# A change to a kernel

A Trainium2 kernel in raw Bass. Each change is traced through the code before it is run; then its result is given, and at the end why.

## The inputs

From the reference program:

~~~python
D_MODEL = 2048
BATCH = 1
SEQ = 512
DEPTH = 1
DEC_BATCH = 8
DEC_SEQ = 4
PAST_LEN = 2048
PAGE_SIZE = 128
MIX_WIDTH = D_MODEL
NSA_HEAD_DIM = 64
NSA_HEADS = (3 * MIX_WIDTH // 4) // NSA_HEAD_DIM
NSA_KV_HEADS = 4
NSA_GROUP = NSA_HEADS // NSA_KV_HEADS
CMP_STRIDE = 16
CMP_LEN = 2 * CMP_STRIDE
SEL_LEN = 64
SEL_TOP_N = 16
NSA_WINDOW = 512
DIL_HEAD_DIM = 128
DIL_CONFIGS = ((128, 1), (512, 4), (2048, 16))
DIL_GROUPS = len(DIL_CONFIGS)
DIL_HEADS = (MIX_WIDTH // 4) // DIL_HEAD_DIM
N_ATT_HEADS = NSA_HEADS + DIL_GROUPS * DIL_HEADS
NUM_BUCKETS = 32
MAX_DISTANCE = 128
N_EXPERT_GROUPS = 4
EXPERTS_PER_GROUP = 4
N_EXPERTS = N_EXPERT_GROUPS * EXPERTS_PER_GROUP
TOP_K_EXPERT = 2
D_EXPERT = D_MODEL // 8
Q_BLOCK = 128
ALPHA = (2 * DEPTH) ** 0.25
BETA = (8 * DEPTH) ** -0.25
IN_Q_NSA = NSA_HEADS * NSA_HEAD_DIM
IN_KV_NSA = 6 * NSA_KV_HEADS * NSA_HEAD_DIM
IN_GATE = NSA_HEADS * 3
IN_DIL = DIL_GROUPS * DIL_HEADS * DIL_HEAD_DIM
NEG = -1e30
TINY = 1e-30
~~~

The reference program's inputs, by name, type and shape:

~~~text
x_prompt: float32 [1, 512, 2048]
x_sample: float32 [8, 4, 2048]
cache_nsa: float32 [1, 160, 128, 4, 4, 64]
cache_nsa_win: float32 [1, 8, 512, 2, 4, 64]
cache_dil0: float32 [1, 8, 128, 2, 4, 128]
cache_dil1: float32 [1, 8, 512, 2, 4, 128]
cache_dil2: float32 [1, 8, 2048, 2, 4, 128]
page_table: int32 [8, 16]
c_prompt: float32 [1, 2048]
c_sample: float32 [8, 2048]
rel_bias: float32 [32, 36]
w_ada: float32 [1, 2048, 12288]
b_ada: float32 [1, 12288]
w_in: float32 [1, 2048, 7752]
cmp_pool: float32 [1, 2, 32, 4]
w_o: float32 [1, 2048, 2048]
ln_g: float32 [1, 2, 2048]
ln_b: float32 [1, 2, 2048]
w_router_group: float32 [1, 2048, 4]
b_router_group: float32 [1, 4]
w_router_expert: float32 [1, 2048, 16]
b_router_expert: float32 [1, 16]
w_gate_up: float32 [1, 16, 2048, 512]
w_down: float32 [1, 16, 256, 2048]
~~~

## The kernel

This version passes the check below. Parts that the changes do not touch are left out, as marked.

~~~python
import math
from contextlib import ExitStack
import numpy as np
import concourse.bass as bass
from concourse import mybir
F32 = mybir.dt.float32
U32 = mybir.dt.uint32
I32 = mybir.dt.int32
ALU = mybir.AluOpType
ACT = mybir.ActivationFunctionType
AX = mybir.AxisListType
P = 128
D = 2048
KT = D // P
SEQ = 512
DB, DS = 8, 4
NS = DB * DS
TOK = SEQ + NS
TT = [(t * P, min(P, TOK - t * P)) for t in range((TOK + P - 1) // P)]
NTT = len(TT)
PAST = 2048
PAGE = 128
N_PAGES = PAST // PAGE
HD, NH, KV, G = 64, 24, 4, 6
DHD, DH, NG = 128, 4, 3
DIL = ((128, 1), (512, 4), (2048, 16))
NBKT = 32
C_Q = 0
C_KV = NH * HD
C_GATE = C_KV + 6 * KV * HD
# ... lines 31 to 33 left out
COLS = C_DV + NG * DH * DHD
BLK = 512
# ... lines 36 to 39 left out
ADA_FIRST = 2
NGT = NE + NX
ALPHA = 2 ** 0.25
NEG = -1e30
# ... lines 44 to 46 left out
R_NSA = 1023
W_NSA = 896
R_DIL = 383
# ... lines 50 to 92 left out
    forced = np.isin(blk, (0, 31, 32)).astype(np.float32)
# ... lines 94 to 96 left out
    for g, (_, dil) in enumerate(DIL):
# ... lines 98 to 121 left out
class Prog:
    def __init__(self, nc, ins, outs):
        self.nc, self.i, self.o = nc, ins, outs
        self.ctx = ExitStack()
        self.phase = None
        self.ring = self.sb("ring", [P, 4, 8, BLK])
        self.xt = self.sb("xt", [P, KT, TOK])
        self.ident = self.sb("ident_sb", [P, P])
# ... lines 130 to 132 left out
        self.ring_used = self.sem("ring_used")
# ... lines 134 to 138 left out
        self.banks = [self.ctx.enter_context(nc.psum_tensor(f"bank{i}", [P, 512], F32)) for i in range(8)]
        self.proj = nc.dram_tensor("proj", [TOK, COLS], F32).ap()
        self.modd = nc.dram_tensor("modd", [9, 4 * D], F32).ap()
        self.mods = nc.dram_tensor("mods", [NS, 4 * D], F32).ap()
        self.od = nc.dram_tensor("od", [NG, SEQ, DH, 130], F32).ap()
# ... lines 144 to 146 left out
        self.rowd = nc.dram_tensor("rowd_d", [NG * DH, R_DIL], F32).ap()
        self.rown = nc.dram_tensor("rown_d", [NH, R_NSA + 1], F32).ap()
        self.tabd = nc.dram_tensor("tabd", [NG * DH, P * R_DIL + P], F32)
    def sb(self, name, shape, dt=F32, ctx=None):
        return (ctx or self.ctx).enter_context(self.nc.sbuf_tensor(name, shape, dt))
    def sem(self, name, ctx=None):
        sem = self.nc.alloc_semaphore(name)
        if ctx is not None:
            if self.phase is not ctx:
                self.phase, own = ctx, []
                self.own = own
                ctx.callback(self.nc.all_engine_barrier)
                ctx.callback(lambda: self.nc.clear_and_free_semaphores(own))
            self.own.append(sem)
        return sem
    def load_half(self, eng, slot, w, row0, col0, width=BLK, wait=None):
        if wait is not None:
            eng.wait_ge(self.ring_used, wait)
        src = w[row0:row0 + 8 * P, bass.ds(col0, width)].rearrange("(t p) c -> p t c", p=P)
        eng.dma_start(self.ring[:, slot, :, 0:width], src).then_inc(self.ring_full[slot], 16)
def load_ada(R, eng, w_ada, b, kp, slot, wait):
    if wait is not None:
        eng.wait_ge(R.ring_used, wait)
    src = w_ada[2 * kp * P:2 * (kp + 1) * P, bass.ds(b * D, D)].rearrange("(t p) c -> p t c", p=P)
    eng.dma_start(R.ring[:, slot, :, :].rearrange("p (t k) c -> p t (k c)", t=2), src).then_inc(R.ring_full[slot], 16)
def ada_product(pe, R, ct, bank, kp, slot):
    for t in range(2):
        for j in range(4):
# ... lines 175 to 181 stand in the diff
    mod, ct = M["mod"], M["ct"]
    with ExitStack() as ctx:
        cs = R.sb("cs", [9, D], ctx=ctx)
# ... lines 185 to 190 stand in the diff
        id_in = R.sem("id_in", ctx)
        x_in = [R.sem(f"x_in{s}", ctx) for s in range(2)]
# ... lines 193 to 197 left out
        mod_done = R.sem("mod_done", ctx)
        modT_ps = R.sem("modT_ps", ctx)
# ... lines 200 to 216 stand in the diff
            for t, (t0, n) in enumerate(TT):
                if t >= 2:
# ... lines 219 to 224 stand in the diff
                eng.dma_start(mod[32 * j:32 * j + 9, :, :], src.to_broadcast([9, 6, BLK])).then_inc(b_in, 16)
        @block.scalar
        def _(act):
            act.wait_ge(c_in, 32)
            act.activation(cs[:, :], cs[:, :], ACT.Silu).then_inc(silu_done, 1)
            for t, (t0, n) in enumerate(TT):
                for j in range(4):
                    u = 4 * t + j
                    act.wait_ge(xT_ps, u + 1)
                    act.activation(R.xt[:, 4 * j:4 * j + 4, t0:t0 + n],
                                   ps_x[u % 2][:, 0:4 * n].rearrange("p (k n) -> p k n", n=n), ACT.Copy).then_inc(xT_done, 1)
        @block.tensor
        def _(pe):
            pe.wait_ge(silu_done, 1)
            pe.wait_ge(id_in, 16)
            for k in range(KT):
                last = pe.transpose(ps_mod[0][:, 9 * k:9 * k + 9], cs[:, k * P:(k + 1) * P], R.ident[0:9, 0:9])
            last.then_inc(ct_ps, 1)
            pe.wait_ge(ct_ready, 1)
            def x_transposes(t, j):
# ... lines 245 to 248 left out
                if u >= 2:
                    pe.wait_ge(xT_done, u - 1)
# ... lines 251 to 257 stand in the diff
                    t, j = (n - 2) // 2, 2 * ((n - 2) % 2)
                    x_transposes(t, j)
                    x_transposes(t, j + 1)
            pe.wait_ge(mod_done, NB)
            pe.wait_ge(xT_done, 4 * NTT)
            for u in range(CB):
                last = pe.transpose(ps_x[u // 4][:, (u % 4) * P:(u % 4 + 1) * P], mod[:, u // 4, (u % 4) * P:(u % 4 + 1) * P], R.ident[:, :])
# ... lines 265 to 279 stand in the diff
            def cols_of(b):
                return modt[:, b * KT:(b + 1) * KT, :].rearrange("p (j c) r -> p j c r", j=4)
# ... lines 282 to 285 left out
            for k in range(KT):
                dve.tensor_scalar(R.xt[:, k, 0:SEQ], R.xt[:, k, 0:SEQ], modt[:, KT + k, 0:1], modt[:, k, 0:1],
                                  ALU.mult, ALU.add)
            for w in range(2):
                dve.tensor_copy(sc_s[:, w, :, :].rearrange("p k (b q) -> p k b q", q=DS),
                                modt[:, w * KT:(w + 1) * KT, 1:9].unsqueeze(3).to_broadcast([P, KT, DB, DS])).then_inc(sc_done, 1)
            xs = R.xt[:, :, SEQ:TOK]
# ... lines 293 to 307 left out
def phase_proj(R, M, w_ada, w_in, first, begin, beside):
    nc = R.nc
    NB = 6 - ADA_FIRST
    mod, ct = M["mod"], M["ct"]
    with ExitStack() as ctx:
# ... lines 313 to 315 left out
        mod_done = R.sem("proj_mod_done", ctx)
# ... lines 317 to 319 left out
        block = ctx.enter_context(nc.Block())
# ... lines 321 to 370 left out
        def _(act):
            def body(b, r, width):
                it = 4 * b + r
                act.wait_ge(stage_free, it + 1)
                for t, (t0, n) in enumerate(TT):
                    w_ = width
                    if t < NTT - 1:
                        act.wait_ge(done, (NTT - 1) * it + t + 1)
                    else:
                        act.wait_ge(R.ring_used, 4 * (first + it) + 2)
                        n, w_ = P, width // 4
                    act.activation(stage[0:n, r % 2, t, 0:w_], R.banks[t][0:n, 0:w_], ACT.Copy).then_inc(evac, 1)
            rounds(act, body)
        @block.vector
        def _(dve):
            with dve.Fori(0, NB) as b:
                dve.wait_ge(R.ring_used, 4 * first + 16 * b + 16)
                cols = mod[:, bass.ds(b + ADA_FIRST, 1), :].rearrange("p a c -> p (a c)")
                dve.tensor_tensor(cols, mod_bank[0][:, :], cols, ALU.add).then_inc(mod_done, 1)
        @block.gpsimd
        def _(eng):
            def body(b, r, width):
                it = 4 * b + r
                for t, (t0, n) in enumerate(TT):
                    eng.wait_ge(evac, NTT * it + t + 1 + NTT)
                    out = stored[(r % 2) * NTT + t]
                    if t == NTT - 1:
                        store_quarters(eng, R.proj, stage[:, r % 2, t, :], it, width, out)
                        break
                    eng.dma_start(R.proj[t0:t0 + n, bass.ds(it * BLK, width)], stage[0:n, r % 2, t, 0:width]).then_inc(out, 16)
# ... lines 401 to 406 left out
            rounds(eng, body)
            eng.wait_ge(mod_done, NB + 1)
# ... lines 409 to 417 stand in the diff
        ws_set = R.sem("ws_set", ctx)
        ws_ps = R.sem("ws_ps", ctx)
        tbl = R.sb("tbl", [NBKT + 1, 36], ctx=ctx)
        ohn = R.sb("ohn", [NBKT + 1, R_NSA], ctx=ctx)
        ohd = R.sb("ohd", [NBKT + 1, NG * R_DIL], ctx=ctx)
        neg_set = R.sem("neg_set", ctx)
        tbl_in = R.sem("tbl_in", ctx)
# ... lines 425 to 427 left out
        block = ctx.enter_context(nc.Block())
        B = R.banks
        @block.sync
        def _(eng):
            eng.dma_start(ohn[:, :], I["oh_nsa"]).then_inc(in_oh, 16)
            eng.dma_start(ohd[:, :], I["oh_dil"]).then_inc(in_oh, 16)
# ... lines 434 to 444 stand in the diff
            pe.wait_ge(pool_in, 48)
            for m in range(9):
                last = pe.matmul(B[5][:, 8 * m:8 * m + 8], oj[:, m * P:(m + 1) * P], pool[:, :], start=True, stop=True)
            last.then_inc(ws_ps, 1)
            pe.wait_ge(tbl_in, 16)
            pe.wait_ge(in_oh, 32)
            pe.matmul(B[0][0:NH, 0:512], tbl[:, 0:NH], ohn[:, 0:512], start=True, stop=True).then_inc(rows_ps, 1)
            pe.matmul(B[1][0:NH, 0:511], tbl[:, 0:NH], ohn[:, 512:1023], start=True, stop=True).then_inc(rows_ps, 1)
            for g in range(NG):
                pe.matmul(B[2 + g][0:DH, 0:R_DIL], tbl[:, NH + g * DH:NH + (g + 1) * DH],
                          ohd[:, g * R_DIL:(g + 1) * R_DIL], start=True, stop=True).then_inc(rows_ps, 1)
        @block.vector
        def _(dve):
            for n, (dst, src) in enumerate([(rown[:, 0:512], B[0][0:NH, 0:512]), (rown[:, 512:1023], B[1][0:NH, 0:511])]
# ... lines 459 to 464 stand in the diff
def spread_bias_rows(R, rown, rowd, eng):
    eng.dma_start(R.rown[:, 0:R_NSA], rown[:, :]).then_inc(R.tab_out, 16)
    eng.dma_start(R.rowd.rearrange("(g h) r -> h g r", g=NG), rowd[:, :, :]).then_inc(R.tab_out, 16)
def spread_dil_rows(R, eng):
    eng.wait_ge(R.tab_out, 32)
    eng.dma_start(R.tabd.ap()[:, 0:P * R_DIL].rearrange("h (p r) -> h p r", p=P),
                  R.rowd.unsqueeze(1).to_broadcast([NG * DH, P, R_DIL])).then_inc(R.tab_out, 16)
def toeplitz(table, row, r, width):
    return table.ap()[row, P - 1:P - 1 + P * (r - 1)].rearrange("(p r) -> p r", r=r - 1)[:, 0:width]
def hankel(rows, row, width):
    at = rows[row, 0:width]
    return bass.AP(at.tensor, at.offset, [[1, P], [1, width]])
def phase_nsa_prompt(R, W, w_o):
    nc, I = R.nc, R.i
    NPAIR = NH // 2
# ... lines 480 to 482 left out
    ROW = ((0, None), (3, 0), (3, 1), (2, 0), (2, 1), (1, None))
    with ExitStack() as ctx:
        ring = R.ring[:, :, :, :].rearrange("p a b c -> p (a b c)")
# ... lines 486 to 507 left out
        block = ctx.enter_context(nc.Block())
# ... lines 509 to 837 left out
    I, O = R.i, R.o
# ... lines 839 to 855 left out
    for g, (win, _) in enumerate(DIL):
        keep = min(win, SEQ)
        for kv, c0 in enumerate((C_DK, C_DV)):
# ... lines 859 to 865 left out
        block = ctx.enter_context(nc.Block())
        @block.gpsimd
        def _(eng):
            eng.wait_ge(R.copied, 16 * R.copies)
def phase_dil_prompt(R):
    nc, I = R.nc, R.i
# ... lines 872 to 886 left out
        block = ctx.enter_context(nc.Block())
# ... lines 888 to 1031 left out
def merge_weights(dve, m, lse, w, tot, ready, wait_act, chain):
# ... lines 1033 to 1042 left out
        ins = dve.tensor_tensor(w[:, g], lse[:, g], tot, ALU.subtract)
# ... lines 1044 to 1048 left out
    for g in range(NG):
        ins = dve.tensor_tensor(w[:, g], w[:, g], tot, ALU.mult)
    link(ins)
    return step[0]
def phase_dil_merge(R):
    nc = R.nc
    with ExitStack() as ctx:
# ... lines 1056 to 1061 left out
        block = ctx.enter_context(nc.Block())
        @block.sync
        def _(eng):
            for g in range(NG):
                eng.dma_start(oc[:, g, :, :].rearrange("p (i h) c -> p i (h c)", i=4),
                              R.od[g].rearrange("(i p) h c -> p i (h c)", p=P)).then_inc(s["in"], 16)
        @block.tensor
        def _(pe):
            pe.wait_ge(s["dve"], 2)
            for h in range(DH):
                for i in range(4):
                    last = pe.transpose(R.banks[h][:, i * P:(i + 1) * P], acc[:, i * DH + h, :], R.ident[:, :])
                last.then_inc(s["out"], 1)
        @block.scalar
        def _(act):
            act.wait_ge(s["in"], 48)
            act.activation(lse[:, :, :], oc[:, :, :, 129], ACT.Ln).then_inc(s["act"], 1)
            act.wait_ge(s["dve"], 1)
            act.activation(w[:, :, :], w[:, :, :], ACT.Exp).then_inc(s["act"], 1)
            for h in (1, 3):
                act.wait_ge(s["out"], h + 1)
                act.activation(R.xt[:, 12 + h, 0:SEQ], R.banks[h][:, :], ACT.Copy)
        @block.vector
        def _(dve):
            n = merge_weights(dve, oc[:, :, :, 128], lse[:, :, :], w[:, :, :], tot[:, :], s["dve"],
                              lambda k: dve.wait_ge(s["act"], k), s["chain"])
            for g in range(NG):
                ins = dve.tensor_tensor(oc[:, g, :, 0:DHD], oc[:, g, :, 0:DHD], w[:, g, :].unsqueeze(2).to_broadcast([P, 16, DHD]), ALU.mult)
            ins.then_inc(s["chain"], 1)
            dve.wait_ge(s["chain"], n + 1)
            dve.tensor_tensor(acc[:, :, :], oc[:, 0, :, 0:DHD], oc[:, 1, :, 0:DHD], ALU.add).then_inc(s["chain"], 1)
            dve.wait_ge(s["chain"], n + 2)
            dve.tensor_tensor(acc[:, :, :], acc[:, :, :], oc[:, 2, :, 0:DHD], ALU.add).then_inc(s["dve"], 1)
            for h in (0, 2):
                dve.wait_ge(s["out"], h + 1)
                dve.tensor_copy(R.xt[:, 12 + h, 0:SEQ], R.banks[h][:, :])
S_SEL, S_SNEW, S_WIN, S_WNEW, S_CMP = 0, PAST, PAST + NS, PAST + NS + 512, PAST + 2 * NS + 512
S_COLS = S_CMP + P
B_SEL, B_WIN, B_CMP, B_NEW = 0, PAST, PAST + 512, PAST + 512 + P
B_COLS = B_NEW + NS + 28
def phase_nsa_sample(R):
    nc, I = R.nc, R.i
    with ExitStack() as ctx:
        ring = R.ring[:, :, :, :].rearrange("p a b c -> p (a b c)")
        xt = R.xt[:, :, :].rearrange("p a b -> p (a b)")
        at = [0]
        def in_xt(n):
            at[0] += n
            assert at[0] <= KT * TOK
# ... lines 1111 to 1117 stand in the diff
        small = R.sb("small", [P, 512], ctx=ctx)
        kts = [in_xt(1024).rearrange("p (a c) -> p a c", a=2) for _ in range(2)]
        win = [in_xt(2048).rearrange("p (j c) -> p j c", j=4) for _ in range(2)]
        pts = [in_xt(512) for _ in range(2)]
        qbd = R.sb("qbd", [P, 2, P], ctx=ctx)
# ... lines 1123 to 1225 stand in the diff
        b0, kt_b, s_b, sm, pt_b = B[0], B[1:3], B[3:5], B[5], B[6:8]
        width = lambda k: P - 1 if CK[k] == "cmp" else 512
        PT = [("cmp", S_CMP, P - 1), ("win", S_WIN, 512), ("winn", S_WNEW, NS)] + \
             [(f"sel{c}", 512 * c, 512) for c in range(4)] + [("seln", S_SNEW, NS)]
        with nc.Block() as block:
            @block.gpsimd
            def _(eng):
                def gather(it, bb):
                    nb = 2 * it + bb
                    eng.wait_ge(s["pg_free"], nb + CR)
                    eng.tensor_copy(idx[:, bb, :], idx_all[:, bass.ds(16 * nb, 16)]).then_inc(s["idx_slot"], 1)
                    eng.wait_ge(s["idx_slot"], nb + 1)
                    eng.tensor_tensor(spare[:, 0:1], neg1, neg1, ALU.add)
                    for g in range(N_PAGES):
# ... lines 1240 to 1250 stand in the diff
                        eng.wait_ge(s["pg_free"], nb + CR)
                        eng.dma_start(win[bb].rearrange("p j c -> p (j c)"),
                                      I["cache_nsa_win"][0, bass.ds(nb, 1)].rearrange("b (p j) k h d -> p (b j k h d)", j=4)).then_inc(s[f"win_in{bb}"], 16)
            @block.tensor
            def _(pe):
                def compress(it, bb):
# ... lines 1257 to 1260 left out
                    def pooled(g, c, k, first):
                        r0, n = 32 * c, 31 if c == 3 else 32
                        w0 = 120 - 8 * g + r0
                        return pe.matmul(b0[r0:r0 + n, 64 * k:64 * k + 64], ws[:, k, w0:w0 + n], pages[bb][:, g, 64 * k:64 * k + 64],
# ... lines 1265 to 1307 left out
                def transpose_p(it, bb, x):
                    r = 8 * (2 * it + bb) + x
                    name, c0, n = PT[x]
# ... lines 1311 to 1320 left out
                def values(it, bb, x, first, end):
                    r = 8 * (2 * it + bb) + x
                    name, c0, n = PT[x]
# ... lines 1324 to 1339 left out
                def before(it, bb):
# ... lines 1341 to 1351 left out
                    pe.matmul(sm[:, 64:97], pts[0][0:P - 1, 0:P], overlap[0:P - 1, :], start=True, stop=True)
                    values(it, bb, 0, True, True).then_inc(s["small_ps"], 1)
# ... lines 1354 to 1360 stand in the diff
                    scores(it, bb, 5)
                    transpose_p(it, bb, 1)
# ... lines 1363 to 1365 left out
                    values(it, bb, 2, False, True).then_inc(s["small_ps"], 1)
                def after(it, bb):
                    nb = 2 * it + bb
                    transpose_p(it, bb, 3)
                    for x in range(3, 8):
                        if x < 7:
                            transpose_p(it, bb, x + 1)
                        if x == 3:
# ... lines 1374 to 1379 stand in the diff
                with pe.Fori(0, DB // 2 - 1) as it:
                    before(it, 0)
# ... lines 1382 to 1395 left out
                last.then_inc(s["o_out"], 1)
            def turned(b, par):
                rows = slice(64 * (b % 2), 64 * (b % 2) + 64)
                src = kt_b[0][rows, (b // 2) * P:(b // 2 + 1) * P].rearrange("p (k r) -> p k r", k=KV)[:, :, 0:24]
                src = src.rearrange("p k (g a q) -> p k g a q", a=2, q=DS)[:, :, :, par, :]
                dst = R.nsaT[64 * par:64 * par + 64, :, 4 * b:4 * b + 4].rearrange("p (k g) q -> p k g q", k=KV)
                return dst, src
            @block.scalar
            def _(act):
                def keys_evac(it, bb, k):
# ... lines 1406 to 1408 left out
                    for pr in range(2):
                        ins = act.activation(kts[k % 2][:, pr, 0:width(k)], kt_b[pr][:, 0:width(k)], ACT.Copy)
                    ins.then_inc(s["kt_ready"], 1)
                def exps(it, bb, which):
                    c0, n = ((S_CMP, P - 1), (S_WIN, 512 + NS), (S_SEL, PAST + NS))[which]
# ... lines 1414 to 1416 left out
                def p_evac(it, bb, x):
                    name, c0, n = PT[x]
# ... lines 1419 to 1425 left out
                def before(it, bb):
                    nb = 2 * it + bb
                    act.wait_ge(s["s_ps"], done(6 * nb - 1))
                    act.activation(qbd[:, :, :], qbd_all[:, bass.ds(nb, 1), :, :].rearrange("p b a r -> p (b a) r"), ACT.Copy).then_inc(s["qbd_ready"], 1)
# ... lines 1430 to 1439 left out
                    exps(it, bb, 2)
# ... lines 1441 to 1447 stand in the diff
                    after(it, 0)
# ... lines 1449 to 1457 left out
                act.wait_ge(s["o_out"], 1)
                for b in range(0, DB, 2):
                    for par in range(2):
                        dst, src = turned(b, par)
                        act.activation(dst, src, ACT.Copy)
            @block.vector
            def _(dve):
# ... lines 1465 to 1494 left out
                def before(it, bb):
# ... lines 1496 to 1509 left out
                    dve.tensor_tensor(imp2, sm[:, 128:161], forced[:, 0:33], ALU.mult).then_inc(s["small_read"], 1)
# ... lines 1511 to 1513 left out
                    dve.wait_ge(s["small_ps"], done(5 * nb + 2))
                    nbias = bias[:, bass.ds(B_NEW + 28 - 4 * nb, NS)]
                    dve.tensor_tensor(e[:, S_SNEW:S_SNEW + NS], sm[:, 0:NS], nbias, ALU.add)
                    dve.tensor_tensor(e[:, S_WNEW:S_WNEW + NS], sm[:, NS:2 * NS], nbias, ALU.add).then_inc(s["small_read"], 1)
# ... lines 1518 to 1521 left out
                    dve.tensor_tensor(sel, sel, bmask[:, 0:32].unsqueeze(2).to_broadcast([P, 32, 64]), ALU.add)
# ... lines 1523 to 1525 left out
                    dve.wait_ge(s["small_ps"], done(5 * nb + 3))
                    dve.scalar_tensor_tensor(ob, sm[:, 256:320], c, ob, ALU.mult, ALU.add).then_inc(s["small_read"], 1)
                def after(it, bb):
                    nb = 2 * it + bb
                    c = coef(it, bb, 2, 1)
                    dve.wait_ge(s["small_ps"], done(5 * nb + 4))
                    ob = o_all[:, bass.ds(nb, 1), :].rearrange("p a d -> p (a d)")
                    dve.scalar_tensor_tensor(ob, sm[:, 256:320], c, ob, ALU.mult, ALU.add).then_inc(s["small_read"], 1)
                    dve.wait_ge(s["small_read"], done(5 * nb + 4))
                    dve.sem_inc(s["pg_free"], 1)
# ... lines 1536 to 1541 stand in the diff
                        after(it, bb)
                dve.wait_ge(s["o_out"], 1)
                for b in range(1, DB, 2):
                    for par in range(2):
                        dst, src = turned(b, par)
                        dve.tensor_copy(dst, src)
def phase_dil_sample(R):
    nc, I = R.nc, R.i
# ... lines 1550 to 1553 left out
    with ExitStack() as ctx:
        xt = R.xt[:, :, :].rearrange("p a b -> p (a b)")
        sd = xt[0:NS, 0:4608].rearrange("p (x g c) -> p x g c", x=3, g=NG)
        oh = xt[0:33, 4608:4608 + NG * DS * 160].rearrange("p (g q c) -> p g q c", g=NG, q=DS)
        rows = [R.ring[:, :, :, :].rearrange("p a b c -> p (a b c)")[:, 4608 * n:4608 * n + 4608].rearrange("p (t c) -> p t c", t=9) for n in range(3)]
# ... lines 1559 to 1567 left out
        bias = R.sb("biasd", [P, NG, 160], ctx=ctx)
        bmask = R.sb("bmaskd", [P, NS], ctx=ctx)
        pick = R.sb("pickd", [P, DB, DH, DS], ctx=ctx)
        tbl = R.sb("tbld", [33, 36], ctx=ctx)
        tblq = xt[0:33, 6912:6912 + NG * DS * P].rearrange("p (g q c) -> p g q c", g=NG, q=DS)
# ... lines 1573 to 1578 left out
        B = R.banks
        block = ctx.enter_context(nc.Block())
        bank_T, bank_S, bank_O, bank_n, bank_x = B[0:2], B[2], B[4:6], B[6], B[7]
        @block.sync
        def _(eng):
            for n in range(2 * DB):
                kv, b = n // DB, n % DB
                if n >= NSLOT:
                    m = n - NSLOT
                    if m < DB:
                        eng.wait_ge(s["T_ps"], NT * (m + 1))
                    else:
                        eng.wait_ge(s["o_ps"], m - DB + 1)
                for g, (win, dil) in enumerate(DIL):
                    src = I[f"cache_dil{g}"][0, b, :, kv].rearrange("r h d -> r (h d)").rearrange("(m j) c -> m j c", j=dil)
                    t0, w = (0, 1) if g == 0 else (1 + 4 * (g - 1), 4)
                    eng.dma_start(rows[n % NSLOT][:, t0:t0 + w, :], src[:, 0:w, :]).then_inc(ld[n % NSLOT], 16)
# ... lines 1596 to 1711 left out
                    dve.tensor_copy(dst, src).then_inc(s["setup"], 1)
            dve.wait_ge(s["ps"], 1)
            dve.tensor_scalar(qT[:, :, :, :].rearrange("p g h t -> p (g h t)"), B[0][:, 0:384], DHD ** -0.5, None, ALU.mult).then_inc(s["setup"], 1)
            dve.tensor_copy(knT[:, :, :, :].rearrange("p g h t -> p (g h t)"), B[1][:, 0:384]).then_inc(s["setup"], 1)
# ... lines 1716 to 1733 left out
            dve.tensor_copy(bias[:, :, :].rearrange("p g c -> p (g c)"), B[3][:, 0:480]).then_inc(s["setup"], 1)
            dve.wait_ge(s["setup"], NG * DS + 3)
            nb = bias[:, :, P:160]
            dve.tensor_tensor(nb, nb, bmask[:, :].unsqueeze(1).to_broadcast([P, NG, NS]), ALU.add).then_inc(s["setup"], 1)
# ... lines 1738 to 1783 left out
    nc, I = R.nc, R.i
    NB = D // BLK
# ... lines 1786 to 1802 left out
        block = ctx.enter_context(nc.Block())
# ... lines 1804 to 1806 left out
        rows = {"g": 0, "sh": 1, "sc": 2}
# ... lines 1808 to 2041 left out
        def _(eng):
            begin(eng)
# ... lines 2044 to 2051 left out
    for n, src in (("lng", "ln_g"), ("lnb", "ln_b")):
# ... lines 2053 to 2057 left out
    nc, I = R.nc, R.i
    NB = D // BLK
# ... lines 2060 to 2062 left out
        ring = R.ring[:, :, :, :].rearrange("p a b c -> p (a b c)")
# ... lines 2064 to 2076 left out
        block = ctx.enter_context(nc.Block())
# ... lines 2078 to 2126 left out
        def _(pe):
            pe.wait_ge(s["s_mean"], 1)
            pe.matmul(R.banks[7][:, 0:2], avg[:, :], mv[:, 4, :], start=True, stop=True).then_inc(s["s_mean_ps"], 1)
            pe.wait_ge(s["s_var"], 1)
            pe.matmul(R.banks[7][:, 2:4], avg[:, :], spread[:, 2:4], start=True, stop=True).then_inc(s["s_var_ps"], 1)
# ... lines 2132 to 2198 left out
    nc, I = R.nc, R.i
# ... lines 2200 to 2206 left out
        before = R.sb("before_sb", [P, P], ctx=ctx)
# ... lines 2208 to 2214 left out
        oh = R.sb("rt_oh", [P, 2, NTT, 16], ctx=ctx)
# ... lines 2216 to 2223 left out
        pr, pe_, pt, pq, pc = (R.sb(f"rt_p{i}", [P, NP], ctx=ctx) for i in range(5))
# ... lines 2225 to 2229 left out
        block = ctx.enter_context(nc.Block())
        @block.sync
        def _(eng):
            eng.dma_start(wr[:, :, 0:4], I["w_router_group"][0].rearrange("(k p) c -> p k c", p=P)).then_inc(s["in"], 16)
            eng.dma_start(wr[:, :, 4:20], I["w_router_expert"][0].rearrange("(k p) c -> p k c", p=P)).then_inc(s["in"], 16)
            eng.dma_start(br[:, 0:4], I["b_router_group"].to_broadcast([P, 4])).then_inc(s["in"], 16)
            eng.dma_start(br[:, 4:20], I["b_router_expert"].to_broadcast([P, 16])).then_inc(s["in"], 16)
            eng.dma_start(first[:, :], I["first"]).then_inc(s["in"], 16)
            eng.dma_start(before[:, :], I["before"]).then_inc(s["in"], 16)
            eng.dma_start(real[:, :], I["real"]).then_inc(s["in"], 16)
            eng.dma_start(pair_no[:, :], I["pair_no"]).then_inc(s["in"], 16)
            eng.dma_start(steps[:, :], I["steps"]).then_inc(s["in"], 16)
        @block.gpsimd
        def _(eng):
            eng.memset(ones[:, :], 1.0).then_inc(s["ones"], 1)
# ... lines 2245 to 2261 left out
        def _(act):
            act.wait_ge(s["to_exp"], 1)
            act.activation(t4[:, :, :], t4[:, :, :], ACT.Exp).then_inc(s["exp"], 1)
            act.wait_ge(s["to_exp"], 2)
            act.activation(m3[:, :], m3[:, :], ACT.Exp).then_inc(s["exp"], 1)
# ... lines 2267 to 2396 left out
        block = ctx.enter_context(nc.Block())
        B = R.banks
# ... lines 2399 to 2526 left out
def build(nc, ins, outs):
    R = Prog(nc, ins, outs)
    w_in, w_o, w_gu, w_dn = ins["w_in"][0], ins["w_o"][0], ins["w_gate_up"][0], ins["w_down"][0]
# ... lines 2530 to 2535 left out
    with R.ctx:
# ... lines 2537 to 2539 left out
        def late_copies(eng):
            copy_new_rows(R, eng)
# ... lines 2542 to 2555 stand in the diff
            W = {"tab_view": lambda h: hankel(R.rown, h, W_NSA)}
            phase_nsa_prompt(R, W, w_o)
        phase_wo_norm(R, w_o, wo_at, load_gu, late_copies)
        with ExitStack() as c:
            W = {"gw": R.sb("gw", [P, 2, NTT], ctx=c), "own": R.sb("own", [P, 2, NGT], U32, ctx=c), "whose": R.sb("whose", [P, NX], I32, ctx=c)}
# ... lines 2561 to 2567 left out
def kernel(**inputs):
# ... lines 2569 to 2573 left out
    arrays, ins = {}, {}
    for name, a in {**inputs, **shape_tables()}.items():
        a = _np.ascontiguousarray(a)
        arrays[f"in_{name}"] = a
        ins[name] = nc.dram_tensor(f"in_{name}", a.shape, _mybir.dt.from_np(a.dtype), kind="ExternalInput").ap()
# ... lines 2579 to 2582 left out
~~~

## The check

Each version is built for the chip and then run in the instruction-level simulator with its race detector on. The run must end, and the outputs must be finite and agree with the reference within bounds. A version can fail by a data race, a semaphore race, a deadlock, NaN or inf, wrong values, a read of memory that it has not written, or a refusal by the build. The simulator fills memory that was never written with NaN and refuses most reads of bytes that still belong to an earlier tile. The race detector takes semaphore waits and drains, with what follows from them, as order. Queue order serves between TensorE's matmuls and transposes, except in the row-tile case below; on another engine it does not order a compute instruction's write after an earlier compute instruction's read, whatever the distance. It also counts as data races, when nothing orders them, two engines on one PSUM bank and 32-partition quadrant, reads included; two matmuls from different row tiles of one tiling mode into one bank and quadrant; and two Pool instructions in which different Q7 cores both read or both write the same 16 partitions, the cores being counted from each operand's start partition. A wait on an engine's compute instruction covers its earlier compute instructions. Most reads of SBUF or PSUM bytes last written under another tensor's name are refused, padding included.

## Change 1, to the kernel above

~~~diff
--- before.py
+++ after.py
@@ -175,7 +175,7 @@
             last = pe.matmul(bank[32 * j:32 * j + 32, :], ct[:, 2 * kp + t, :], R.ring[:, slot, 4 * t + j, :],
                              start=(kp == 0 and t == 0), stop=(kp == 7 and t == 1))
     last.then_inc(R.ring_used, 1)
-def phase_ada(R, M, w_ada, w_in):
+def phase_ada(R, M, w_ada, w_in, tblq):
     nc, I = R.nc, R.i
     NB = ADA_FIRST
     CB = 2 * KT // 4
@@ -185,6 +185,10 @@
         modt = R.sb("modt", [P, 2 * KT, 9], ctx=ctx)
         sc_s = R.sb("sc_s", [P, 2, KT, NS], ctx=ctx)
         xn = R.sb("xn", [P, 2, D], ctx=ctx)
+        ohs = R.sb("ohs", [33, 2, 4, 512], ctx=ctx)
+        oh_in = [R.sem(f"oh_in{s}", ctx) for s in range(2)]
+        bias_ps = R.sem("bias_ps", ctx)
+        bias_done = R.sem("bias_done", ctx)
         c_in = R.sem("c_in", ctx)
         ct_zero = R.sem("ct_zero", ctx)
         b_in = R.sem("b_in", ctx)
@@ -200,17 +204,21 @@
         modT_done = R.sem("modT_done", ctx)
         sc_done = R.sem("sc_done", ctx)
         block = ctx.enter_context(nc.Block())
-        ps_mod, ps_x = R.banks[0:2], R.banks[2:4]
+        ps_mod, ps_x, ps_b = R.banks[0:2], R.banks[2:4], R.banks[4:6]
+        NC = (B_COLS + 511) // 512
+        bw = [min(512, B_COLS - 512 * c) for c in range(NC)]
         @block.sync
         def _(eng):
-            for n in range(8 * NB):
-                load_ada(R, eng, w_ada, n // 8, n % 8, n % 4, n - 3 if n >= 4 else None)
+            for n in range(4, 8 * NB):
+                load_ada(R, eng, w_ada, n // 8, n % 8, n % 4, n - 3)
             for s in range(2):
                 R.load_half(eng, s, w_in, s * 8 * P, 0, wait=8 * NB - 3 + s)
             for s in range(2, 4):
                 load_ada(R, eng, w_ada, NB, s - 2, s, 8 * NB - 3 + s)
         @block.gpsimd
         def _(eng):
+            def one_hots(c):
+                eng.dma_start(ohs[:, c % 2, :, 0:bw[c]], I["oh_smp"].rearrange("p (q c) -> p q c", q=DS)[:, :, 512 * c:512 * c + bw[c]]).then_inc(oh_in[c % 2], 16)
             eng.dma_start(cs[0:1, :], I["c_prompt"]).then_inc(c_in, 16)
             eng.dma_start(cs[1:9, :], I["c_sample"]).then_inc(c_in, 16)
             eng.dma_start(R.ident[:, :], I["ident"]).then_inc(id_in, 16)
@@ -219,6 +227,12 @@
                     eng.wait_ge(xT_ps, 4 * (t - 1))
                 src = I["x_prompt"][0, t0:t0 + n, :] if t < 4 else I["x_sample"].rearrange("b q d -> (b q) d")
                 eng.dma_start(xn[0:n, t % 2, :], src).then_inc(x_in[t % 2], 16)
+                if t == 1:
+                    for c in range(2):
+                        one_hots(c)
+            for c in range(2, NC):
+                eng.wait_ge(bias_ps, c - 1)
+                one_hots(c)
             eng.wait_ge(ct_zero, 2)
             for j in range(4):
                 src = I["b_ada"].rearrange("a (b j c) -> a j b c", b=6, j=4)[:, j]
@@ -251,7 +265,16 @@
                 for k in range(4):
                     last = pe.transpose(ps_x[u % 2][:, k * n:(k + 1) * n], xn[0:n, t % 2, (4 * j + k) * P:(4 * j + k + 1) * P], R.ident[0:n, 0:n])
                 last.then_inc(xT_ps, 1)
+            def sample_bias(c):
+                pe.wait_ge(oh_in[c % 2], 16 * (c // 2) + 16)
+                if c >= 2:
+                    pe.wait_ge(bias_done, c - 1)
+                for q in range(DS):
+                    last = pe.matmul(ps_b[c % 2][:, 0:bw[c]], tblq[:, q, :], ohs[:, c % 2, q, 0:bw[c]], start=(q == 0), stop=(q == DS - 1))
+                last.then_inc(bias_ps, 1)
             for n in range(8 * NB):
+                if 3 <= n < 3 + 2 * NC and n % 2:
+                    sample_bias((n - 3) // 2)
                 pe.wait_ge(R.ring_full[n % 4], 16 * (n // 4) + 16)
                 ada_product(pe, R, ct, ps_mod[n // 8], n % 8, n % 4)
                 if 2 <= n < 2 + 2 * NTT:
@@ -265,15 +288,22 @@
             last.then_inc(modT_ps, 1)
         @block.vector
         def _(dve):
+            def modulation(b):
+                dve.wait_ge(R.ring_used, 8 * b + 8)
+                dve.tensor_tensor(mod[:, b, :], ps_mod[b][:, :], mod[:, b, :], ALU.add).then_inc(mod_done, 1)
             dve.memset(ct[:, :, :], 0.0).then_inc(ct_zero, 1)
             dve.memset(mod[:, :, :], 0.0).then_inc(ct_zero, 1)
             dve.wait_ge(ct_ps, 1)
             dve.wait_ge(ct_zero, 2)
             dve.tensor_copy(ct[:, :, 0:9], ps_mod[0][:, 0:9 * KT].rearrange("p (k n) -> p k n", n=9)).then_inc(ct_ready, 1)
-            dve.wait_ge(b_in, 64)
-            for b in range(NB):
-                dve.wait_ge(R.ring_used, 8 * b + 8)
-                dve.tensor_tensor(mod[:, b, :], ps_mod[b][:, :], mod[:, b, :], ALU.add).then_inc(mod_done, 1)
+            for c in range(NC):
+                dve.wait_ge(bias_ps, c + 1)
+                dve.tensor_copy(R.bias_s[:, 512 * c:512 * c + bw[c]], ps_b[c % 2][:, 0:bw[c]]).then_inc(bias_done, 1)
+                if c == 2:
+                    dve.wait_ge(b_in, 64)
+                    modulation(0)
+            for b in range(1, NB):
+                modulation(b)
             dve.wait_ge(modT_ps, 1)
             def turned(b):
                 return ps_x[b][:, :].rearrange("p (c j r) -> p j c r", c=4, j=4)[:, :, :, 0:9]
@@ -409,9 +439,13 @@
             for j in range(4):
                 eng.dma_start(R.modd.rearrange("r (b j c) -> j r b c", b=4, j=4)[j], mod[32 * j:32 * j + 9, ADA_FIRST:6, :]).then_inc(modd_out, 16)
             eng.wait_ge(modd_out, 64)
-def phase_bias_rows(R, rown, rowd):
+def phase_bias_rows(R, rown, rowd, tblq, w_ada):
     nc, I = R.nc, R.i
     with ExitStack() as ctx:
+        rowid = R.sb("rowid_sb", [P, 1], ctx=ctx)
+        pt_i = R.sb("pt_i", [P, P], I32, ctx=ctx)
+        idx_in = R.sem("idx_in", ctx)
+        tblq_set = R.sem("tblq_set", ctx)
         oj = R.sb("oj", [32, 9 * P], ctx=ctx)
         pool = R.sb("pool", [32, 8], ctx=ctx)
         pool_in = R.sem("pool_in", ctx)
@@ -434,11 +468,16 @@
             eng.dma_start(oj[:, :], I["oh_pool"]).then_inc(pool_in, 16)
             for kv in range(2):
                 eng.dma_start(pool[:, 4 * kv:4 * kv + 4], I["cmp_pool"][0, kv]).then_inc(pool_in, 16)
+            eng.dma_start(rowid[:, :], I["rowid"]).then_inc(idx_in, 16)
+            eng.dma_start(pt_i[:, :], I["page_table"].rearrange("b g -> (b g)").rearrange("(a c) -> a c", a=1).to_broadcast([P, P])).then_inc(idx_in, 16)
+            for n in range(4):
+                load_ada(R, eng, w_ada, n // 8, n % 8, n, None)
         @block.gpsimd
         def _(eng):
             eng.memset(tbl[:, :], NEG).then_inc(neg_set, 1)
             eng.wait_ge(neg_set, 1)
             eng.dma_start(tbl[0:NBKT, :], I["rel_bias"]).then_inc(tbl_in, 16)
+            eng.memset(tblq[:, :, :], 0.0).then_inc(tblq_set, 1)
             eng.memset(R.ws[:, :, :], 0.0).then_inc(ws_set, 1)
         @block.tensor
         def _(pe):
@@ -459,6 +498,13 @@
                                            + [(rowd[:, g, :], B[2 + g][0:DH, 0:R_DIL]) for g in range(NG)]):
                 dve.wait_ge(rows_ps, n + 1)
                 dve.tensor_copy(dst, src).then_inc(rows_done, 1)
+            dve.wait_ge(tbl_in, 16)
+            dve.wait_ge(tblq_set, 1)
+            for q in range(DS):
+                dst = tblq[:, q, :].rearrange("p (k r) -> p k r", k=KV)[:, :, 0:24].rearrange("p k (g q) -> p k g q", q=DS)[:, :, :, q]
+                dve.tensor_copy(dst, tbl[:, 0:NH].rearrange("p (k g) -> p k g", k=KV))
+            dve.wait_ge(idx_in, 32)
+            dve.tensor_scalar(R.idx_all[:, :], pt_i[:, :], float(PAGE), rowid[:, 0:1], ALU.mult, ALU.add)
             dve.wait_ge(ws_set, 1)
             dve.wait_ge(ws_ps, 1)
             dve.tensor_copy(R.ws[:, :, 119:128], B[5][:, 0:72].rearrange("p (m k) -> p k m", k=8))
@@ -1111,7 +1157,7 @@
             return xt[:, at[0] - n:at[0]]
         odd_pages = R.sb("odd_pages", [P, 16, 1024], ctx=ctx)
         pages = [ring.rearrange("p (g c) -> p g c", g=16), odd_pages[:, :, :]]
-        bias = R.sb("bias_s", [P, B_COLS], ctx=ctx)
+        bias = R.bias_s
         qbd_all = R.sb("qbd_all", [P, DB, 2, P], ctx=ctx)
         e = R.sb("e_s", [P, S_COLS], ctx=ctx)
         ws = R.ws
@@ -1123,103 +1169,23 @@
         kcn = R.sb("kcn", [P, 512], ctx=ctx)
         o_all = R.sb("o_all", [P, DB, HD], ctx=ctx)
         skv = in_xt(1536)[0:NS].rearrange("p (a b) -> p a b", a=6)
-        gsum = R.sb("gsum", [P, P], ctx=ctx)
         knt = small[:, 0:128].rearrange("p (k a t) -> p k a t", k=2, a=2)
         gates = small[:, 128:152].rearrange("p (b c) -> p b c", c=3)
         overlap, forced = small[:, 152:185], small[:, 185:251]
         imp, imp2, m8 = small[:, 251:284], small[:, 284:317], small[:, 317:325]
         bmask = small[:, 325:358]
-        idx_all = small[:, 358:486].bitcast(U32)
-        rowid = small[:, 486:487]
+        idx_all = R.idx_all
+        gsum = small[:, 358:486]
         mxs, nms, dens, coefs = (small[:, 487 + 4 * k:491 + 4 * k] for k in range(4))
         neg1, mxn = small[:, 503:504], small[:, 504:506]
         spare = small[:, 506:507]
         idx = R.sb("idx", [P, 2, 16], U32, ctx=ctx)
-        oh = ring[0:33, 0:4 * B_COLS].rearrange("p (q c) -> p q c", q=4)
-        tail = 4 * B_COLS
-        sq = ring[0:NS, tail:tail + 1536]
-        tblq = ring[0:33, tail + 1536:tail + 2048].rearrange("p (q r) -> p q r", q=4)
-        tbl = ring[0:33, tail + 2048:tail + 2084]
-        pt_i = ring[:, tail + 3248:tail + 3376].bitcast(I32)
-        s = {n: R.sem("ns_" + n, ctx) for n in ("in", "kv_in", "gate_in", "tbl_in", "set", "ps", "setup", "setup_act", "idx_ready", "o_out",
+        sq = e[0:NS, 0:1536]
+        s = {n: R.sem("ns_" + n, ctx) for n in ("in", "gate_in", "set", "ps", "setup", "setup_act", "o_out",
              "idx_slot", "pg_free", "win_in0", "win_in1", "comp", "kc_ready", "qbd_ready", "kt_ps", "kt_ready", "s_ps", "s_read",
              "small_ps", "small_read", "nm", "exps", "pcn", "pt_ps", "pt_ready", "link", "fin")}
         pg_in = [[R.sem(f"pg_in{b}{c}", ctx) for c in range(4)] for b in range(2)]
         B = R.banks
-        with nc.Block() as block:
-            @block.sync
-            def _(eng):
-                for pr in range(2):
-                    for par in range(2):
-                        c0 = (2 * pr + par) * G * HD
-                        eng.dma_start(sq.rearrange("p (r g a d) -> p r a g d", r=2, g=G, a=2)[:, pr, par],
-                                      R.proj[SEQ:TOK, c0:c0 + G * HD].rearrange("t (g d) -> t g d", g=G)).then_inc(s["in"], 16)
-                eng.dma_start(skv.rearrange("p a b -> p (a b)"), R.proj[SEQ:TOK, C_KV:C_KV + 1536]).then_inc(s["in"], 16)
-                eng.dma_start(oh, I["oh_smp"].rearrange("p (q c) -> p q c", q=4)).then_inc(s["in"], 16)
-                eng.dma_start(gsum[:, :], I["group_sum"]).then_inc(s["in"], 16)
-                eng.dma_start(overlap, I["overlap"]).then_inc(s["in"], 16)
-                eng.dma_start(forced, I["forced"]).then_inc(s["in"], 16)
-                eng.dma_start(rowid, I["rowid"]).then_inc(s["in"], 16)
-                eng.dma_start(pt_i, I["page_table"].rearrange("b g -> (b g)").rearrange("(a c) -> a c", a=1).to_broadcast([P, P])).then_inc(s["in"], 16)
-                eng.wait_ge(s["set"], 2)
-                eng.dma_start(tbl[0:NBKT, :], I["rel_bias"]).then_inc(s["tbl_in"], 16)
-                for h in range(NH):
-                    r0 = 32 * (h // G) + 4 * (h % G)
-                    eng.dma_start(gates[r0:r0 + 4, :, :], R.proj[SEQ:TOK, C_GATE + 3 * h:C_GATE + 3 * h + 3].rearrange("(b q) c -> q b c", q=DS)).then_inc(s["gate_in"], 16)
-            @block.gpsimd
-            def _(eng):
-                eng.memset(tbl, NEG).then_inc(s["set"], 1)
-                eng.memset(small[:, 128:152], 0.0).then_inc(s["set"], 1)
-                eng.memset(tblq, 0.0).then_inc(s["set"], 1)
-                eng.memset(qbd_all[:, :, :, :], 0.0).then_inc(s["set"], 1)
-                eng.memset(neg1, -1.0).then_inc(s["set"], 1)
-            @block.scalar
-            def _(act):
-                act.wait_ge(s["gate_in"], 16 * NH)
-                act.activation(gates, gates, ACT.Sigmoid).then_inc(s["setup_act"], 1)
-            @block.tensor
-            def _(pe):
-                pe.wait_ge(s["in"], 16 * 11)
-                for pr in range(2):
-                    for g in range(G):
-                        src = sq[:, (pr * G + g) * P:(pr * G + g + 1) * P]
-                        last = pe.transpose(B[6][:, (pr * G + g) * NS:(pr * G + g + 1) * NS], src, R.ident[0:NS, 0:NS])
-                last.then_inc(s["ps"], 1)
-                for kind in range(2):
-                    for pr in range(2):
-                        last = pe.transpose(B[7][:, (2 * kind + pr) * NS:(2 * kind + pr + 1) * NS],
-                                            skv[:, 2 + 2 * kind, pr * P:(pr + 1) * P], R.ident[0:NS, 0:NS])
-                last.then_inc(s["ps"], 1)
-                pe.wait_ge(s["setup"], 4)
-                for q in range(DS):
-                    for c in range(6):
-                        w = min(512, B_COLS - 512 * c)
-                        last = pe.matmul(B[c][:, 0:w], tblq[:, q, :], oh[:, q, 512 * c:512 * c + w], start=(q == 0), stop=(q == DS - 1))
-                last.then_inc(s["ps"], 1)
-            @block.vector
-            def _(dve):
-                dve.wait_ge(s["tbl_in"], 16)
-                dve.wait_ge(s["set"], 5)
-                for q in range(DS):
-                    dst = tblq[:, q, :].rearrange("p (k r) -> p k r", k=KV)[:, :, 0:24].rearrange("p k (g q) -> p k g q", q=DS)[:, :, :, q]
-                    dve.tensor_copy(dst, tbl[:, 0:NH].rearrange("p (k g) -> p k g", k=KV)).then_inc(s["setup"], 1)
-                dve.wait_ge(s["in"], 16 * 11)
-                dve.tensor_scalar(idx_all, pt_i, float(PAGE), rowid, ALU.mult, ALU.add).then_inc(s["setup"], 1)
-                dve.wait_ge(s["ps"], 1)
-                for pr in range(2):
-                    for par in range(2):
-                        rows = slice(64 * par, 64 * par + 64)
-                        c0 = 32 * (2 * pr + par)
-                        for g in range(G):
-                            dve.tensor_scalar(qbd_all[rows, :, pr, c0 + 4 * g:c0 + 4 * g + 4],
-                                              B[6][rows, (pr * G + g) * NS:(pr * G + g + 1) * NS].rearrange("p (b q) -> p b q", q=DS),
-                                              HD ** -0.5, None, ALU.mult).then_inc(s["setup"], 1)
-                dve.wait_ge(s["ps"], 2)
-                dve.tensor_copy(small[:, 0:128], B[7][:, 0:128]).then_inc(s["setup"], 1)
-                dve.wait_ge(s["ps"], 3)
-                for c in range(6):
-                    w = min(512, B_COLS - 512 * c)
-                    dve.tensor_copy(bias[:, 512 * c:512 * c + w], B[c][:, 0:w]).then_inc(s["setup"], 1)
         CK = ("sel0", "cmp", "sel1", "sel2", "sel3", "win")
         CR = 64
         done = lambda n: n + 1 + CR
@@ -1240,11 +1206,25 @@
                         eng.indirect_dma_start(out=pages[bb][:, g, :], out_offset=None, in_=I["cache_nsa"].rearrange("l n t a h d -> (l n t) (a h d)"),
                                                in_offset=bass.IndirectOffsetOnAxis(ap=idx[:, bb, g:g + 1], axis=0)).then_inc(pg_in[bb][g // 4], 16)
                 eng.sem_inc(s["pg_free"], CR + 1)
+                eng.wait_ge(s["set"], 2)
                 with eng.Fori(0, DB // 2) as it:
                     for bb in range(2):
                         gather(it, bb)
             @block.sync
             def _(eng):
+                for pr in range(2):
+                    for par in range(2):
+                        c0 = (2 * pr + par) * G * HD
+                        eng.dma_start(sq.rearrange("p (r g a d) -> p r a g d", r=2, g=G, a=2)[:, pr, par],
+                                      R.proj[SEQ:TOK, c0:c0 + G * HD].rearrange("t (g d) -> t g d", g=G)).then_inc(s["in"], 16)
+                eng.dma_start(skv.rearrange("p a b -> p (a b)"), R.proj[SEQ:TOK, C_KV:C_KV + 1536]).then_inc(s["in"], 16)
+                eng.dma_start(gsum, I["group_sum"]).then_inc(s["in"], 16)
+                eng.dma_start(overlap, I["overlap"]).then_inc(s["in"], 16)
+                eng.dma_start(forced, I["forced"]).then_inc(s["in"], 16)
+                eng.wait_ge(s["set"], 1)
+                for h in range(NH):
+                    r0 = 32 * (h // G) + 4 * (h % G)
+                    eng.dma_start(gates[r0:r0 + 4, :, :], R.proj[SEQ:TOK, C_GATE + 3 * h:C_GATE + 3 * h + 3].rearrange("(b q) c -> q b c", q=DS)).then_inc(s["gate_in"], 16)
                 with eng.Fori(0, DB // 2) as it:
                     for bb in range(2):
                         nb = 2 * it + bb
@@ -1354,7 +1334,7 @@
                     transpose_keys(it, bb, 4)
                     scores(it, bb, 3)
                     pe.wait_ge(s["small_read"], done(5 * nb))
-                    pe.matmul(sm[:, 128:161], gsum[:, :], imp, start=True, stop=True).then_inc(s["small_ps"], 1)
+                    pe.matmul(sm[:, 128:161], gsum, imp, start=True, stop=True).then_inc(s["small_ps"], 1)
                     transpose_keys(it, bb, 5)
                     scores(it, bb, 4)
                     new_scores(it, bb)
@@ -1374,6 +1354,17 @@
                             pe.wait_ge(s["small_read"], done(5 * nb + 3))
                         last = values(it, bb, x, x == 3, x == 7)
                     last.then_inc(s["small_ps"], 1)
+                pe.wait_ge(s["in"], 16 * 8)
+                for pr in range(2):
+                    for g in range(G):
+                        src = sq[:, (pr * G + g) * P:(pr * G + g + 1) * P]
+                        last = pe.transpose(B[6][:, (pr * G + g) * NS:(pr * G + g + 1) * NS], src, R.ident[0:NS, 0:NS])
+                last.then_inc(s["ps"], 1)
+                for kind in range(2):
+                    for pr in range(2):
+                        last = pe.transpose(B[7][:, (2 * kind + pr) * NS:(2 * kind + pr + 1) * NS],
+                                            skv[:, 2 + 2 * kind, pr * P:(pr + 1) * P], R.ident[0:NS, 0:NS])
+                last.then_inc(s["ps"], 1)
                 for n in ("kc_ready", "kt_ready", "pt_ready", "exps", "qbd_ready"):
                     pe.sem_inc(s[n], CR)
                 compress(0, 0)
@@ -1441,7 +1432,10 @@
                 def after(it, bb):
                     for x in range(3, 8):
                         p_evac(it, bb, x)
+                act.wait_ge(s["gate_in"], 16 * NH)
+                act.activation(gates, gates, ACT.Sigmoid).then_inc(s["setup_act"], 1)
                 kc_evac(0, 0)
+                act.wait_ge(s["setup"], 4 * G + 1)
                 with act.Fori(0, DB // 2 - 1) as it:
                     before(it, 0)
                     kc_evac(it, 1)
@@ -1536,6 +1530,22 @@
                     dve.sem_inc(s["fin"], 1)
                 for n in ("s_read", "small_read", "nm", "pcn", "s_ps", "small_ps", "kt_ps", "pt_ps", "comp", "fin"):
                     dve.sem_inc(s[n], CR)
+                dve.memset(small[:, 128:152], 0.0).then_inc(s["set"], 1)
+                dve.memset(neg1, -1.0).then_inc(s["set"], 1)
+                dve.memset(qbd_all[:, :, :, :], 0.0)
+                dve.drain()
+                dve.wait_ge(s["ps"], 1)
+                for pr in range(2):
+                    for par in range(2):
+                        rows = slice(64 * par, 64 * par + 64)
+                        c0 = 32 * (2 * pr + par)
+                        for g in range(G):
+                            dve.tensor_scalar(qbd_all[rows, :, pr, c0 + 4 * g:c0 + 4 * g + 4],
+                                              B[6][rows, (pr * G + g) * NS:(pr * G + g + 1) * NS].rearrange("p (b q) -> p b q", q=DS),
+                                              HD ** -0.5, None, ALU.mult).then_inc(s["setup"], 1)
+                dve.wait_ge(s["ps"], 2)
+                dve.tensor_copy(small[:, 0:128], B[7][:, 0:128]).then_inc(s["setup"], 1)
+                dve.wait_ge(s["setup_act"], 1)
                 with dve.Fori(0, DB // 2) as it:
                     for bb in range(2):
                         before(it, bb)
@@ -2542,14 +2552,19 @@
             copy_old_rows(R, eng, DB - 1)
         with ExitStack() as c2:
             R.ws = R.sb("ws", [P, 8, 247], ctx=c2)
+            R.idx_all = R.sb("idx_all", [P, P], U32, ctx=c2)
+            c1 = c2.enter_context(ExitStack())
+            R.bias_s = R.sb("bias_s", [P, B_COLS], ctx=c1)
             with ExitStack() as c:
                 rown = R.sb("rown", [NH, R_NSA], ctx=c)
                 rowd = R.sb("rowd", [DH, NG, R_DIL], ctx=c)
-                phase_bias_rows(R, rown, rowd)
+                tblq = R.sb("tblq", [NBKT + 1, DS, P], ctx=c)
+                phase_bias_rows(R, rown, rowd, tblq, ins["w_ada"][0])
                 M = {"mod": R.sb("mod", [P, 6, BLK], ctx=c), "ct": R.sb("ct", [P, KT, 32], ctx=c)}
-                phase_ada(R, M, ins["w_ada"][0], w_in)
+                phase_ada(R, M, ins["w_ada"][0], w_in, tblq)
                 phase_proj(R, M, ins["w_ada"][0], w_in, proj_at, lambda eng: spread_bias_rows(R, rown, rowd, eng), beside)
             phase_nsa_sample(R)
+            c1.close()
             phase_dil_sample(R)
             phase_dil_prompt(R)
             phase_dil_merge(R)
~~~

### Trace

1. Hunks in order.
- `phase_ada`: takes `tblq`; new `ohs` [33,2,4,512], sems `oh_in`, `bias_ps`, `bias_done`; `ps_b` = banks 4,5; first four `load_ada` removed; gpsimd `one_hots`; PE `sample_bias`; DVE copies into `R.bias_s`, `modulation(0)` after c=2.
- `phase_bias_rows`: `rowid`, `pt_i`, `idx_in`, `tblq_set`; four `load_ada`; `tblq` memset and fill; `R.idx_all` computed.
- `phase_nsa_sample`: `bias = R.bias_s`; `gsum` into `small[:, 358:486]`; `sq = e[0:NS, 0:1536]`; the setup block removed, the parts that stay in this phase moved into the main block on sync, PE, ACT, DVE, where gpsimd gains a wait on `set`.
- `build`: `R.idx_all`, `R.bias_s` under `c1`, `tblq`; `c1.close()` after the sample phase.

2. Sizes. B_NEW = 2048+512+128 = 2688, B_COLS = 2748, NC = 6 (equal to the old `range(6)`), bw = 512×5, 188. NB = 2, so n runs 0..15. `sample_bias` fires at n = 3,5,7,9,11,13 for c = 0..5. `x_transposes` run at n = 2..11, with t = (n-2)//2.

3. Ring loads. The four loads moved to `phase_bias_rows` increment `ring_full[0..3]` to 16. Their declaration is left out; `ring_used` is made without a ctx. In `phase_ada` PE waits `ring_full[n % 4] >= 16*(n//4)+16`, which is 16 for n=0..3. The sync load n=4 waits `ring_used >= 1`. Counts are as before, and the PE wait orders each read.

4. Cycle search in `phase_ada`. Gpsimd order: x0, x1, oh0, oh1, x2 (needs `xT_ps>=4`, given at n=3), x3 (`>=8`, n=5), x4 (`>=12`, n=7), then oh2 (needs `bias_ps>=1`, n=3), oh3 (`>=2`, n=5), oh4 (`>=3`), oh5 (`>=4`), then `b_ada`.
- PE calls `sample_bias(2)` at the start of n=7 and waits `oh_in[0] >= 16*(2//2)+16 = 32`, that is, oh2.
- oh2 is issued on gpsimd only after x4's wait `eng.wait_ge(xT_ps, 4 * (t - 1))` with t=4: `xT_ps >= 12`.
- `xT_ps` history: n=2 gives u=0,1 (2); n=3 gives 4; n=4 gives 6; n=5 gives 8; n=6: t=2, j=0,1 gives 10; n=7: t=2, j=2,3 gives 12.
- The `x_transposes` of n=7 stand after `ada_product` in the loop body, while `sample_bias((n - 3) // 2)` stands first.

5. Is the order in step 4 right? The loop body reads: `if 3 <= n < 3 + 2 * NC and n % 2: sample_bias(...)`, `pe.wait_ge(R.ring_full...)`, `ada_product`, `if 2 <= n < 2 + 2 * NTT:` transposes. At the start of n=7, `xT_ps` is at most 10. n=7 gives (7-3)//2 = 2, so c=2, and PE stops on `oh_in[0] >= 32`. `oh_in[0]` has one DMA so far (oh0, 16). The second, `one_hots(2)`, is in `for c in range(2, NC)`, after the whole `for t` loop of gpsimd. That loop holds `if t >= 2: eng.wait_ge(xT_ps, 4 * (t - 1))`; TT has five entries (544 tokens: four of 128, one of 32), so t=4 waits for 12. Each `x_transposes` call ends with one `last.then_inc(xT_ps, 1)`. Lines 245 to 248 are left out, but the ACT side waits `xT_ps >= u + 1` per u = 4t+j, which fixes one increment per call. Only PE increments `xT_ps`, and the two increments from 10 to 12 lie behind its blocked wait. Gpsimd waits on PE, PE waits on gpsimd: a cycle on every schedule.

6. Recount of the earlier trips, to see that nothing blocks or fails before. n=2: t=0, j=0: u=0,1. n=3: `sample_bias(0)` needs `oh_in[0]>=16`, issued right after x1 with no wait; passes; then t=0, j=2: u=2,3, `xT_ps`=4. Gpsimd issues x2. n=4: t=1, u=4,5. n=5: `sample_bias(1)` needs `oh_in[1]>=16`; passes; u=6,7, `xT_ps`=8; gpsimd issues x3. n=6: t=(6-2)//2=2, j=0: u=8,9, `xT_ps`=10. n=7: `sample_bias(2)`, blocked; gpsimd stands at t=4 needing 12. The count agrees with step 5.

7. Faults before the hang, in `phase_bias_rows`. `tblq`: gpsimd memset then `tblq_set`; DVE waits `tblq_set >= 1` and `tbl_in >= 16`. `tbl` was memset before its DMA with `neg_set`, so row 32 is covered through that chain. The four copies write columns with distinct q in distinct `tblq[:, q, :]`, disjoint. `idx_in >= 32` covers both of its DMAs; `rowid` is an fp32 pointer scalar, `pt_i` int32 as in the removed line. The `tblq` copies carry no increment; the later `R.ws` copy and the phase's `all_engine_barrier` callback follow. Whether that barrier drains DVE is not printed. The ring loads may still be in flight at the barrier, with `ring_full` not among the phase's freed semaphores if made without ctx.

8. PSUM banks 4 and 5 in `phase_ada`. c=0 writes bank 4, c=1 bank 5; DVE reads each after `bias_ps >= c+1`; reuse waits `bias_done >= c-1`. Matmul operands: `tblq[:, q, :]` 33×128, `ohs` 33×512, output 512 fp32, one bank, `start` at q=0. DVE reads bank 4 while PE writes banks 0, 2, 3, 5 and ACT reads 2, 3: different banks. `oh_in[s]` has one DMA in flight per slot, reuse guarded by `bias_ps >= c-1`. No race up to c=1.

9. Space in `phase_ada`, per partition: ring 64 KiB, xt 34 KiB, `ws` 7.7, `bias_s` 10.7, `rown`/`rowd` 8.5, `tblq` 2, `mod` 12, `ct` 2, `cs` 8, `xn` 16, `sc_s` 4, `modt` 1.1, `ohs` 16, small ones about 1.5: near 188 KiB, under about 208. In the sample phase `bias_s` existed already, `gsum` is dropped and `idx_all` added, net zero. In `phase_proj`, 13 KiB is added over buffers that are left out, so that total cannot be formed. `c1` is entered before `c` and closed after it, in stack order.

10. Sample phase, briefly. `s["in"]` now has 4+1+3 = 8 DMAs, matching `16 * 8`. `set` counts DVE's two memsets in queue order. `setup` reaches 24+1 = 25, which ACT awaits before its loop; `kc_evac(0, 0)` stands before that. `sq` aliases `e`, whose later writes by DVE follow `s["ps"]`. PE's later use of banks 6,7 against DVE's setup reads depends on left-out waits. None of this is reached.

11. Weighing. The cycle of steps 4 to 6 rests on printed lines only and is certain on every schedule: PE waits for `oh_in[0] >= 32` at n=7, gpsimd waits for `xT_ps >= 12` before issuing oh2. Earlier accesses close by their waits; a space refusal in `phase_proj` is possible but not shown. The version should hang in `phase_ada`.

Verdict before the run: it deadlocks (chance of passing: 3 in 100).

### Result

The version deadlocked.

~~~text
DeadlockException: Deadlock detected!
simulate(): machine quiescent with 16 timeline(s) still parked — deadlock:
  core 0 I-158: parked on SemWait { wait: SyncWait { sync_type: semaphore, id: 104, ant_name: Some("ring_used"), wait_mode: sem_ge_imm, wait_value: Some(8), wait_reg: None }, receive_overhead_ns: 0 }
  core 0 I-189: parked on SemWait { wait: SyncWait { sync_type: semaphore, id: 122, ant_name: Some("xT_ps"), wait_mode: sem_ge_imm, wait_value: Some(12), wait_reg: None }, receive_overhead_ns: 8 }
  core 0 I-228: parked on SemWait { wait: SyncWait { sync_type: semaphore, id: 122, ant_name: Some("xT_ps"), wait_mode: sem_ge_imm, wait_value: Some(11), wait_reg: None }, receive_overhead_ns: 8 }
  core 0 I-393: parked on SemWait { wait: SyncWait { sync_type: semaphore, id: 109, ant_name: Some("oh_in0"), wait_mode: sem_ge_imm, wait_value: Some(32), wait_reg: None }, receive_overhead_ns: 12 }
[cut]
~~~

## Trying a fix

Step 5 found this cycle: I-393 is PE's `oh_in0` wait for 32, I-189 gpsimd's `xT_ps` wait for 12. ACT's 11 (I-228) and sync's `ring_used` 8 (I-158) follow from PE stopping; the list is cut. Trip 7's transposes must precede `sample_bias(2)`.

~~~diff
--- before.py
+++ after.py
@@ -274,6 +274,4 @@
                 last.then_inc(bias_ps, 1)
             for n in range(8 * NB):
-                if 3 <= n < 3 + 2 * NC and n % 2:
-                    sample_bias((n - 3) // 2)
                 pe.wait_ge(R.ring_full[n % 4], 16 * (n // 4) + 16)
                 ada_product(pe, R, ct, ps_mod[n // 8], n % 8, n % 4)
@@ -282,4 +280,6 @@
                     x_transposes(t, j)
                     x_transposes(t, j + 1)
+                if 3 <= n < 3 + 2 * NC and n % 2:
+                    sample_bias((n - 3) // 2)
             pe.wait_ge(mod_done, NB)
             pe.wait_ge(xT_done, 4 * NTT)
~~~

Trip 7 now raises `xT_ps` to 12 before PE waits for 32, so gpsimd issues x4 and `one_hots(2)`. `one_hots(5)` needs only `bias_ps` 4, from trip 9, so `b_ada` lands before trip 13 needs `bias_done` 4. No count, bank or buffer changes, and the build already passed its space limits. The risk is the rewritten sample phase, which the first run never reached and whose bank reuse rests partly on left-out waits. Chance of passing: 77 in 100.

The patched version passed the check.

The run confirms that the version ends with outputs in bounds, so the sample phase passes too; the patched version was not run on a chip. The patch cures the cycle by reordering PE's own instructions, and adds no wait. It keeps the whole change and the trip of each `sample_bias` call; given up is only that call's place ahead of the trip's `ada_product` and transposes. That trip 7's transposes must precede `sample_bias(2)` holds only for gpsimd's order as printed. `one_hots(2)` itself needs only `bias_ps` 1, from trip 3, so issuing it ahead of gpsimd's wait for `xT_ps` 12 would break the cycle too.

## Why change 1 failed

The rule comes from the code: a queue stopped on a wait issues nothing behind it. A consumer's wait must therefore not stand ahead of an instruction on its own queue that the producer's queue waits for before it issues the producer. Before the change, phase_ada's gpsimd loop waited on PE for transposes alone, and the bias loads stood in the sample phase's own block. A chip would hang too (not run); the Trainium skill, "Debugging Trainium Hangs", names unsatisfiable semaphore waits as a cause of hangs.

The trace in hindsight. Steps 4 to 6 decided it, and their values hold. Step 5 quoted the one increment per `x_transposes` call, which the diff prints, and used ACT's waits only beside the left-out lines 245 to 248. Step 7 rested on left-out declarations for `ring_full` and on a barrier whose drain is not printed; step 9 could not form the `phase_proj` total; step 10 rested on left-out waits for banks 6 and 7. The first run built, which settles the space doubt. The patched version keeps all those lines and passes, so the checker accepts them; that settles nothing about the chip. The trace named no second fault, and the run showed none.

To carry over. When new work is put on a queue behind existing waits and its consumer stands on another queue, find for each piece the semaphore values its queue must pass first. Then check that no increment counted on for those values stands behind the consumer's wait, on the consumer's own queue or through the waits of other queues.
